# A change to a kernel

A Trainium2 kernel in raw Bass. Each change is traced through the code before it is run; then its result is given, and at the end why.

## The inputs

From the reference program:

~~~python
D_MODEL = 1024
BATCH = 1
SEQ = 256
DEPTH = 2
N_A_LAYERS = DEPTH // 2
N_B_LAYERS = DEPTH - N_A_LAYERS
HG_HEADS = 8
HG_DK = D_MODEL // HG_HEADS
HG_DV = D_MODEL // HG_HEADS
HG_CHUNK = 32
SW_Q_HEADS = 16
SW_KV_HEADS = 4
SW_HEAD_DIM = D_MODEL // SW_Q_HEADS
SW_GROUP = SW_Q_HEADS // SW_KV_HEADS
SW_WINDOW = 128
ROPE_THETA = 500000.0
ROPE_DIMS = SW_HEAD_DIM // 4
PEER_HEADS = 8
PEER_NKEYS = 128
PEER_EXPERTS = PEER_NKEYS * PEER_NKEYS
PEER_QDIM = 256
PEER_HALF = PEER_QDIM // 2
PEER_TOPK = 16
PEER_TOKEN_BLOCK = 128
DN_ALPHA = (2.0 * DEPTH) ** 0.25
DN_BETA = (8.0 * DEPTH) ** -0.25
LN_EPS = 1e-5
RMS_EPS = 1e-6
kernel_name = "yoco_hgrn2_swa_sink_peer_deepnorm"
F32 = jnp.float32
_drawn_inputs = setup_inputs
def setup_inputs(seed: int = 0) -> dict:
    key = jax.random.key(seed)
    ks = jax.random.split(key, 20)
    D = D_MODEL
    HGW = HG_HEADS * HG_DK
    nrm = jax.random.normal
    x = nrm(ks[0], (BATCH, SEQ, D), F32)
    positions = (jnp.arange(SEQ, dtype=jnp.int32)[None, :]
                 + jax.random.randint(ks[1], (BATCH, 1), 0, SEQ, dtype=jnp.int32))
    col_scale = jnp.concatenate([jnp.ones((2 * HGW,), F32), DN_BETA * jnp.ones((HGW,), F32),
                                 jnp.ones((HGW,), F32)]) * (D ** -0.5)
    hg_w_in = nrm(ks[2], (N_A_LAYERS, D, 4 * HGW), F32) * col_scale
    hg_lb = 0.1 * nrm(ks[3], (N_A_LAYERS + 1, HGW), F32)
    hg_norm_w = 1.0 + 0.02 * nrm(ks[4], (N_A_LAYERS, HG_HEADS * HG_DV), F32)
    hg_w_o = nrm(ks[5], (N_A_LAYERS, HG_HEADS * HG_DV, D), F32) * ((HG_HEADS * HG_DV) ** -0.5) * DN_BETA
    sw_w_q = nrm(ks[6], (N_B_LAYERS, D, SW_Q_HEADS * SW_HEAD_DIM), F32) * (D ** -0.5)
    sw_sinks = 0.5 * nrm(ks[7], (N_B_LAYERS, SW_Q_HEADS), F32)
    sw_w_o = nrm(ks[8], (N_B_LAYERS, SW_Q_HEADS * SW_HEAD_DIM, D), F32) * ((SW_Q_HEADS * SW_HEAD_DIM) ** -0.5) * DN_BETA
    kvw = SW_KV_HEADS * SW_HEAD_DIM
    w_kv = jnp.concatenate([nrm(ks[9], (D, kvw), F32) * (D ** -0.5),
                            nrm(ks[10], (D, kvw), F32) * (D ** -0.5) * DN_BETA], axis=1)
    peer_w_q = nrm(ks[11], (DEPTH, D, PEER_HEADS * PEER_QDIM), F32) * (D ** -0.5)
    peer_sub_keys = nrm(ks[12], (DEPTH, PEER_HEADS, 2, PEER_NKEYS, PEER_HALF), F32) * (PEER_HALF ** -0.5)
    peer_u = nrm(ks[13], (DEPTH, PEER_EXPERTS, D), F32) * (D ** -0.5)
    peer_v = nrm(ks[14], (DEPTH, PEER_EXPERTS, D), F32) * DN_BETA
    ln_mix_g = 1.0 + 0.02 * nrm(ks[15], (DEPTH, D), F32)
    ln_mix_b = 0.02 * nrm(ks[16], (DEPTH, D), F32)
    ln_ffn_g = 1.0 + 0.02 * nrm(ks[17], (DEPTH, D), F32)
    ln_ffn_b = 0.02 * nrm(ks[18], (DEPTH, D), F32)
    return {"x": x, "positions": positions, "hg_w_in": hg_w_in, "hg_lb": hg_lb,
            "hg_norm_w": hg_norm_w, "hg_w_o": hg_w_o, "sw_w_q": sw_w_q, "sw_sinks": sw_sinks,
            "sw_w_o": sw_w_o, "w_kv": w_kv, "peer_w_q": peer_w_q, "peer_sub_keys": peer_sub_keys,
            "peer_u": peer_u, "peer_v": peer_v, "ln_mix_g": ln_mix_g, "ln_mix_b": ln_mix_b,
            "ln_ffn_g": ln_ffn_g, "ln_ffn_b": ln_ffn_b}
def setup_inputs(seed=0):
    import zlib
    import numpy as np
    out = dict(_drawn_inputs(seed))
    spreads = {}
    factors = {'hg_lb': 2.963, 'sw_sinks': 29.238}
    for name, (base, spread) in spreads.items():
        noise = np.random.default_rng([zlib.crc32(name.encode()), seed]).standard_normal(out[name].shape)
        drawn = base * np.exp(spread * noise) if base else spread * noise
        out[name] = __import__('jax').numpy.asarray(drawn.astype(out[name].dtype))
    for name, factor in factors.items():
        out[name] = (out[name] * factor).astype(out[name].dtype)
    return out
~~~

## The kernel

This version passes the check below. Parts that the changes do not touch are left out, as marked.

~~~python
from contextlib import ExitStack
import numpy as np
import concourse.bass as bass
from concourse import mybir
F32 = mybir.dt.float32
F32R = mybir.dt.float32r
BF16 = mybir.dt.bfloat16
I32 = mybir.dt.int32
U32 = mybir.dt.uint32
ALU = mybir.AluOpType
ACT = mybir.ActivationFunctionType
AX = mybir.AxisListType.X
P = 128
D = 1024
SEQ = 256
TB = SEQ // P
DC = D // P
HEADS = 8
CHUNK = 32
NCH = SEQ // CHUNK
CPB = P // CHUNK
QH = 16
KVH = 4
GRP = QH // KVH
HD = D // QH
ROPE = HD // 4
HALF = ROPE // 2
THETA = 500000.0
TOPK = 16
NKEYS = 128
NHC = 2 * HEADS
DEPTH = 2
ALPHA = (2.0 * DEPTH) ** 0.25
LN_EPS = 1e-5
RMS_EPS = 1e-6
LOWEST = -3.0e38
TWO_PI = 6.283185307179586
# ... lines 38 to 40 left out
PI_IN = 3.1415925
ROUND = 12582912.0
UNIT = 1024
RAW = 4
RING = 4
AHEAD = 2
U_F = 0
U_Q = U_F + DC
U_I = U_Q + DC
U_G = U_I + DC
U_O0 = U_G + DC
U_PQ0 = U_O0 + DC
U_EARLY0 = U_PQ0 + NHC
U_KV = U_EARLY0 + 2 * NKEYS
U_WQ = U_KV + DC // 2
U_O1 = U_WQ + DC
U_PQ1 = U_O1 + DC
U_EARLY1 = U_PQ1 + NHC
N_UNITS = U_EARLY1 + 2 * NKEYS
EARLY = 24
EARLY_EXP = 4
TILES_LOOP = 4
TRIPS = (NKEYS - EARLY - 4) // TILES_LOOP
U_PQ = (U_PQ0, U_PQ1)
U_EARLY = (U_EARLY0, U_EARLY1)
U_DOWN = tuple(u + EARLY for u in U_EARLY)
U_REST = tuple(u + 2 * EARLY for u in U_EARLY)
U_END = tuple(u + 2 * NKEYS for u in U_EARLY)
OH = 8
QT = 512 // NKEYS
GATE_TRIPS = SEQ // (4 * QT)
STOP_UNITS = {1: U_PQ0 + 4, 2: U_KV + 4, 3: U_PQ1 + 4}
def head_at(j):
    return 2 * (j % 2) + j // 2
class Chain:
    def __init__(self, eng, sem):
        self.eng, self.sem, self.n, self.more = eng, sem, 0, 0
    def __call__(self, ins):
        self.n += 1
        ins.then_inc(self.sem, 1)
        self.eng.wait_ge(self.sem, self.n + self.more)
    def enter(self, i, per_trip):
        self.start, self.per_trip, self.more = self.n, per_trip, i * per_trip
    def leave(self, trips):
        assert self.n - self.start == self.per_trip, (self.n - self.start, self.per_trip)
        self.n, self.more = self.start + self.per_trip * trips, 0
def build(nc, xT, positions, stream, keys, lb, norm_w, sinks, ln, out, stages=99):
    with ExitStack() as ctx:
        def sb(name, shape, dt=F32):
            return ctx.enter_context(nc.sbuf_tensor(name, shape, dt))
        def sem(name):
            return ctx.enter_context(nc.semaphore(name))
# ... lines 93 to 110 left out
        def overlaid(*groups):
            sizes = []
            keep = {}
            for g in groups:
                inner = ExitStack()
                for name, shape, dt in g:
                    keep[name] = inner.enter_context(nc.sbuf_tensor(name, shape, dt))
                sizes.append(sum(int(np.prod(s[1:])) * (2 if dt == BF16 else 4) for _, s, dt in g))
                inner.close()
            ctx.enter_context(nc.sbuf_tensor(f"room_{groups[0][0][0]}", [P, max(sizes) // 4], F32))
            return keep
# ... lines 122 to 126 left out
        hi, lo, onehot2, weighted = his["hi"], los["lo"], his["onehot2"], los["weighted"]
# ... lines 128 to 134 left out
        big = overlaid(
            [("gates", [P, NKEYS, SEQ], F32)],
            [("fT", [P, HEADS, SEQ], F32), ("kT", [P, HEADS, SEQ], F32), ("decT", [P, HEADS, SEQ], F32),
             ("qT", [P, HEADS, SEQ], F32), ("klT", [P, HEADS, SEQ], F32), ("kl_row", [P, TB, D], F32),
             ("v_row", [P, TB, D], F32), ("g_row", [P, TB, D], F32), ("o_row", [P, TB, D], F32),
             ("state", [P, NCH, D], F32), ("att", [P, TB, D], F32), ("norm_t", [P, D], F32),
             ("first", [P, SEQ], F32), ("tmp", [P, SEQ], F32), ("mask_att", [P, P], I32),
             ("mask_first", [P, CHUNK], F32), ("lb_t", [P, 2, HEADS], F32), ("lb_m", [P, HEADS], F32),
             ("lb_f", [P, HEADS], F32), ("lb_1", [P, HEADS], F32), ("ssq", [P, TB, HEADS], F32),
# ... lines 144 to 166 left out
        B = type("Big", (), big)
        h_row, ln_par = B.h_row, B.ln_par
        acc = ctx.enter_context(nc.psum_tensor("acc", [P, TB, D], F32))
        wk = ctx.enter_context(nc.psum_tensor("wk", [P, 4, 512], F32))
        raw_in = [sem(f"raw_in{i}") for i in range(RAW)]
        hi_ready, lo_ready, unit_done = sem("hi_ready"), sem("lo_ready"), sem("unit_done")
# ... lines 173 to 190 left out
        q_ready, sc_ready, sc_copied, sc_done = (
            sem("q_ready"), sem("sc_ready"), sem("sc_copied"), sem("sc_done"))
        gate_in, gate_exp, choice_ready, choice_turned, choice_read = (
            sem("gate_in"), sem("gate_exp"), sem("choice_ready"), sem("choice_turned"), sem("choice_read"))
        onehot1_ready, onehot2_ready = sem("onehot1_ready"), sem("onehot2_ready")
        weighted_pool, weighted_act = sem("weighted_pool"), sem("weighted_act")
        gate_mm, gate_read, early_weighed = sem("gate_mm"), sem("gate_read"), sem("early_weighed")
        w_hi_ready = sem("w_hi_ready")
        act_ready, w_ready, tile_done = sem("act_ready"), sem("w_ready"), sem("tile_done")
        aq_read, akv_read, roped, a_turned, a_turn_read = (
            sem("aq_read"), sem("akv_read"), sem("roped"), sem("a_turned"), sem("a_turn_read"))
# ... lines 202 to 206 left out
        def split_hi(act, c, i=0):
            if type(i) is int and c + RING * i >= N_UNITS:
                return
            act.wait_ge(raw_in[c % RAW], 16 * (c // RAW + 1) + 16 * i)
            if type(i) is not int or c >= RING:
                act.wait_ge(unit_done, c - RING + 1 + RING * i)
            act.activation(hi[:, c % RING, :], raw[:, c % RAW, :], ACT.Copy).then_inc(hi_ready, 1)
        def split_lo(eng, c, i=0):
            if type(i) is int and c + RING * i >= N_UNITS:
                return
            eng.wait_ge(hi_ready, c + 1 + RING * i)
            eng.tensor_tensor(lo[:, c % RING, :], raw[:, c % RAW, :], hi[:, c % RING, :].bitcast(F32),
                              ALU.subtract).then_inc(lo_ready, 1)
        @block.sync
        def _(sp):
            n_units = N_UNITS if stages > 90 else STOP_UNITS.get(stages, N_UNITS)
            for c in range(RING):
                sp.dma_start(raw[:, c % RAW, :], stream[c]).then_inc(raw_in[c % RAW], 16)
                if c == 0:
                    xt_raw = B.o_row[:].rearrange("p a b -> p (a b)").rearrange("p (c t) -> p c t", c=DC)
                    for k in range(4):
                        sp.dma_start(xt_raw[:, 2 * k:2 * k + 2, :], xT[:, 2 * k:2 * k + 2, :]).then_inc(
                            xT_in[k], 16)
            with sp.Fori(1, n_units // RING) as i:
                for c in range(RING):
                    sp.wait_ge(lo_ready, c - RAW + 1 + RING * i)
# ... lines 233 to 238 left out
        def _(pool):
# ... lines 240 to 260 left out
                own(pool.memset(B.freq[:, k:k + 1], float(np.float32(THETA) ** np.float32(-2 * k / ROPE))))
            pool.memset(B.att[:], 0.0).then_inc(consts, 1)
            pool.wait_ge(lo_ready, U_Q + AHEAD)
            with pool.Fori(0, (U_O0 - U_Q) // RING) as i:
                for c in range(RING):
                    split_lo(pool, U_Q + AHEAD + c, i)
            def weigh_onehots(l):
                def step(c, i):
                    n = 4 * GATE_TRIPS * l + c
                    pool.wait_ge(onehot1_ready, 2 * GATE_TRIPS * l + c // 2 + 1 + 2 * i)
                    if n >= 4 or type(i) is not int:
                        pool.wait_ge(gate_mm, n - 3 + 4 * i)
                    gate = gateT[:, bass.ds(4 * QT * i + QT * c, QT)]
                    pool.tensor_tensor(
                        weighted[:, c],
                        onehot1[:, c // 2, :, c % 2 * QT:(c % 2 + 1) * QT].rearrange("p k t -> p t k"),
                        gate.unsqueeze(2).broadcast_to([P, QT, NKEYS]), ALU.mult).then_inc(
                        weighted_pool, 1)
                pool.wait_ge(choice_read, TB * (l + 1))
                for c in range(3):
                    step(c, 0)
                with pool.Fori(1, GATE_TRIPS) as i:
                    for c in range(3):
                        step(c, i)
            for k in range(min(2 * DEPTH, stages)):
                if k % 2 == 0:
                    pool.wait_ge(unit_done, (U_O0, U_O1)[k // 2] + 1)
                    pool.dma_start(B.keys_t[:], keys[k // 2]).then_inc(keys_in, 16)
                else:
                    pool.wait_ge(unit_done, U_END[k // 2] - 8)
                for a in range(2):
                    pool.dma_start(ln_par[:, a, :], ln[k, a:a + 1, :].rearrange("a d -> (a d)")
                                   .partition_broadcast(P)).then_inc(par_in, 16)
                if k % 2 == 0 and stages > k + 1:
                    pool.wait_ge(lo_ready, U_PQ[k // 2] + AHEAD)
                    with pool.Fori(0, (NHC + EARLY) // RING) as i:
                        for c in range(RING):
                            split_lo(pool, U_PQ[k // 2] + AHEAD + c, i)
                    weigh_onehots(k // 2)
                if k == 1 and stages > 2:
# ... lines 301 to 308 left out
        def _(pe):
            def col_unit(c, i, bank, parts=None):
                pe.wait_ge(lo_ready, c + 1 + RING * i)
                s = c % RING
                for dc in range(DC):
                    if parts is not None and dc % 2 == 0:
                        pe.wait_ge(parts, dc // 2 + 1)
                    wh, wl = hi[:, s, dc * P:(dc + 1) * P], lo[:, s, dc * P:(dc + 1) * P]
                    o = wk[:, bank, 0:SEQ]
                    pe.matmul(o, wh, hT_hi[:, dc, :], start=(dc == 0), stop=False)
                    pe.matmul(o, wh, hT_lo[:, dc, :], start=False, stop=False)
                    last = pe.matmul(o, wl, hT_hi[:, dc, :], start=False, stop=(dc == DC - 1))
                last.then_inc(unit_done, 1)
            def residual(tb):
                t = slice(tb * P, (tb + 1) * P)
                for dc in range(DC):
                    o = acc[:, tb, dc // 2 * 2 * P:(dc // 2 + 1) * 2 * P]
                    eye = ident_pad[:, 1 - dc % 2:3 - dc % 2, :].rearrange("p a b -> p (a b)")
                    pe.matmul(o, hT_hi[:, dc, t], eye, start=(dc % 4 == 0), stop=False,
                              skip_group_check=True)
                    pe.matmul(o, hT_lo[:, dc, t], eye, start=False, stop=False, skip_group_check=True)
            def row_unit(u, k, dsts, start=True, block0=None):
                pe.wait_ge(lo_ready, u + k + 1)
                s = (u + k) % RING
                for tb in range(TB):
                    for j in range(2):
# ... lines 335 to 340 left out
                        last = pe.matmul(dsts[tb], hl, wh, start=False, stop=(dc == DC - 1),
                                         skip_group_check=True)
                    if tb == 0 and block0 is not None:
                        last.then_inc(block0, 1)
                last.then_inc(unit_done, 1)
            def row_units(u, dsts, start=True, block0=None):
                for k in range(4):
                    row_unit(u, k, dsts, start, block0 if k == 3 else None)
            def turn(n, src, rows=None):
                for g in range(4):
                    tb, half = divmod(g, 2)
                    if half == 0 and rows is not None:
                        pe.wait_ge(row_ready, rows + tb + 1)
                    for b in range(4):
                        dc = 4 * half + b
                        last = pe.transpose(wk[:, g, b * P:(b + 1) * P], src[:, tb, dc * P:(dc + 1) * P],
                                            ident[:])
                    last.then_inc(turned, 1)
                pe.wait_ge(turn_lo, 4 * n + 4)
            def hgrn():
                for c in range(4):
                    col_unit(U_F + c, 0, c, xT_ready if c == 0 else None)
                with pe.Fori(1, 4) as i:
                    for c in range(4):
                        pe.wait_ge(proj_read, c - 3 + 4 * i)
                        col_unit(U_F + c, i, c)
                pe.wait_ge(proj_read, 2 * DC)
                for g in range(2):
# ... lines 369 to 385 left out
                def chunk_delta(c):
                    tb, r = c // CPB, slice(c % CPB * CHUNK, (c % CPB + 1) * CHUNK)
                    if c >= 2:
                        pe.wait_ge(state_ready, c - 1)
                    for h in range(HEADS):
                        f = slice(h * P, (h + 1) * P)
                        last = pe.matmul(wk[:, 2 * (c % 2) + h // 4, h % 4 * P:(h % 4 + 1) * P],
                                         B.kl_row[r, tb, f], B.v_row[r, tb, f], start=True, stop=True)
                    last.then_inc(delta, 1)
# ... lines 395 to 427 left out
            def scores(l, c, i):
                n = NHC * l + c
                pe.wait_ge(q_ready, n + 1 + 4 * i)
                if n >= 2 or type(i) is not int:
                    pe.wait_ge(sc_copied, n - 1 + 4 * i)
                key = B.keys_t[:, bass.ds(c + 4 * i, 1), :].rearrange("p o k -> p (o k)")
                for tb in range(TB):
                    t = slice(tb * P, (tb + 1) * P)
                    last = pe.matmul(wk[:, 2 + c % 2, t], B.q_t[:, c % 2, t], key, start=True, stop=True)
                last.then_inc(sc_ready, 1)
            def choice_step(l, c, i):
                n = NHC * l + c
                if n >= 2 or type(i) is not int:
                    pe.wait_ge(q_ready, n - 1 + 4 * i)
                col_unit(U_PQ[l] + c, i, c % 2)
                if c >= 1:
                    scores(l, c - 1, i)
            def peer(l):
                for c in range(4):
                    if c == 1:
                        pe.wait_ge(keys_in, 16 * (l + 1))
                    choice_step(l, c, 0)
                with pe.Fori(1, 4) as i:
                    for c in range(4):
                        if c == 0:
                            pe.wait_ge(q_ready, NHC * l - 1 + 4 * i)
                            col_unit(U_PQ[l], i, 0)
                            scores(l, 3, i - 1)
                        else:
                            choice_step(l, c, i)
                scores(l, 3, 3)
                for tb in range(TB):
                    residual(tb)
                pe.wait_ge(q_ready, NHC * (l + 1))
                pe.wait_ge(sc_copied, NHC * (l + 1))
                for c in range(4):
                    col_unit(U_EARLY[l] + c, 0, c)
                with pe.Fori(1, EARLY // 4) as i:
                    for c in range(4):
                        pe.wait_ge(act_ready, NKEYS * l + c - 3 + 4 * i)
                        col_unit(U_EARLY[l] + c, i, c)
                pe.wait_ge(act_ready, NKEYS * l + EARLY)
                for tb in range(TB):
                    pe.wait_ge(choice_ready, TB * l + tb + 1)
                    for a, src in enumerate((B.gate[:, tb].rearrange("p h k -> p (h k)"),
                                             B.key_sel[:, tb, 0, :], B.key_sel[:, tb, 1, :])):
                        last = pe.transpose(wk[:, tb, a * P:(a + 1) * P], src, ident[:])
                    last.then_inc(choice_turned, 1)
                def gate_step(c, i):
                    n = 4 * GATE_TRIPS * l + c
                    pe.wait_ge(onehot2_ready, 2 * GATE_TRIPS * l + c // 2 + 1 + 2 * i)
                    if c < 3:
                        pe.wait_ge(weighted_pool, 3 * GATE_TRIPS * l + c + 1 + 3 * i)
                    else:
                        pe.wait_ge(weighted_act, GATE_TRIPS * l + 1 + i)
                    if n >= 4 or type(i) is not int:
                        pe.wait_ge(gate_read, n - 3 + 4 * i)
                        pe.wait_ge(early_weighed, 2 * GATE_TRIPS * l + c // 2 - 1 + 2 * i)
                    for b in range(QT):
                        last = pe.matmul(wk[:, c, b * P:(b + 1) * P], onehot2[:, c // 2, c % 2 * QT + b, :],
                                         weighted[:, c, b, :], start=True, stop=True)
                    last.then_inc(gate_mm, 1)
                pe.wait_ge(choice_read, TB * (l + 1))
                for c in range(4):
                    gate_step(c, 0)
                with pe.Fori(1, GATE_TRIPS) as i:
                    for c in range(4):
                        gate_step(c, i)
                def down(c, i, n, slot, final=False):
                    pe.wait_ge(lo_ready, c + 1 + RING * i)
                    pe.wait_ge(w_ready, NKEYS * l + n + 1)
                    s = c % RING
                    for tb in range(TB):
                        wh, wl = w_hi[:, slot, tb * P:(tb + 1) * P], w_lo[:, slot, tb * P:(tb + 1) * P]
                        for half in range(2):
                            f = slice(half * 512, (half + 1) * 512)
                            pe.matmul(acc[:, tb, f], wh, hi[:, s, f], start=False, stop=False,
                                      skip_group_check=True)
                            pe.matmul(acc[:, tb, f], wh, lo[:, s, f], start=False, stop=False,
                                      skip_group_check=True)
                            last = pe.matmul(acc[:, tb, f], wl, hi[:, s, f], start=False, stop=final,
                                             skip_group_check=True)
                        if tb == 0 and final:
                            last.then_inc(sum_block0, 1)
                    last.then_inc(unit_done, 1)
                with pe.Fori(0, EARLY // 4) as i:
                    for c in range(4):
                        down(U_DOWN[l] + c, i, c + 4 * i, c % 2)
                u = U_REST[l]
                pe.wait_ge(gate_read, 4 * GATE_TRIPS * (l + 1))
                pe.wait_ge(early_weighed, 2 * GATE_TRIPS * (l + 1))
                col_unit(u, 0, EARLY % 4)
                col_unit(u + 1, 0, (EARLY + 1) % 4)
                down(u + 2, 0, EARLY, 0)
                with pe.Fori(0, TRIPS) as i:
                    for b in range(TILES_LOOP):
                        n = EARLY + 1 + b
                        c = u + 3 + 2 * b
                        pe.wait_ge(act_ready, NKEYS * l + n - 2 + 4 * i)
                        col_unit(c, 2 * i, (n + 1) % 4)
                        down(c + 1, 2 * i, n + 4 * i, n % 2)
                c = U_END[l] - 5
                for n in (NKEYS - 3, NKEYS - 2):
                    pe.wait_ge(act_ready, NKEYS * l + n - 2)
                    col_unit(c, 0, (n + 1) % 4)
                    down(c + 1, 0, n, n % 2)
                    c += 2
# ... lines 535 to 538 left out
                def turn_group(g, blocks):
                    bank = (g + 2) % 4
                    for b in range(4):
                        last = pe.transpose(wk[:, bank, b * P:(b + 1) * P], blocks[b], ident[:])
                    last.then_inc(a_turned, 1)
# ... lines 544 to 573 left out
                def value_step(n):
                    tb, kv = divmod(n, KVH)
                    pe.wait_ge(probs, n + 1)
                    parts = (0, 1) if tb else (1,)
                    if n >= 1:
                        pe.wait_ge(p_read, n)
                    for j in range(GRP):
                        for part in parts:
                            o = wk[:, j // 2, (j % 2 * 2 + part) * P:(j % 2 * 2 + part + 1) * P]
                            last = pe.transpose(o, B.prob[:, n % 2, j, part * P:(part + 1) * P], ident[:])
                    last.then_inc(p_turned, 1)
# ... lines 585 to 623 left out
        def _(act):
            own = Chain(act, act_own)
            def turn_step(n):
                for g in range(4):
                    tb, half = divmod(g, 2)
                    act.wait_ge(turned, 4 * n + g + 1)
                    act.activation(hT_hi[:, 4 * half:4 * half + 4, tb * P:(tb + 1) * P],
                                   wk[:, g, :].rearrange("p (b t) -> p b t", b=4),
                                   ACT.Copy).then_inc(turn_hi, 1)
            def norm_step(k):
                act.wait_ge(var_ready, k + 1)
                act.activation(rstd[:], rinv[:], ACT.Sqrt).then_inc(rstd_ready, 1)
            def hgrn():
# ... lines 637 to 643 left out
                for c in range(DC):
                    split_hi(act, U_F + c + AHEAD)
                    act.wait_ge(unit_done, U_F + c + 1)
                    act.activation(B.fT[:, c, :], wk[:, c % 4, 0:SEQ], ACT.Sigmoid).then_inc(proj_read, 1)
                act.wait_ge(lb_shift, 1)
                act.activation(B.lb_t[:], B.lb_t[:], ACT.Exp).then_inc(lb_exp, 1)
                with act.Fori(0, 2) as i:
                    for c in range(4):
                        split_hi(act, U_Q + c + AHEAD, i)
                        act.wait_ge(unit_done, U_Q + c + 1 + RING * i)
                        act.activation(B.qT[:, bass.ds(4 * i + c, 1), :].rearrange("p o t -> p (o t)"),
                                       wk[:, c, 0:SEQ], ACT.Silu).then_inc(proj_read, 1)
                for g in range(2):
                    for k in range(4):
                        split_hi(act, U_I + 4 * g + k + AHEAD)
                    act.wait_ge(unit_done, U_I + 4 * g + 4)
                    act.activation(B.v_row[:, :, g * 512:(g + 1) * 512], wk[:, 2 * g:2 * g + 2, :],
                                   ACT.Copy).then_inc(row_read, 1)
# ... lines 662 to 668 left out
                act.wait_ge(consts, 1)
                for a, scale in enumerate((0.0, 1.0, 0.0)):
                    last = act.activation(ident_pad[:, a, :], ident[:], ACT.Copy, scale=scale)
                last.then_inc(ident_ready, 1)
# ... lines 673 to 675 left out
                act.activation(cos_t[:], B.ang[:], ACT.Sin).then_inc(tables, 1)
                act.wait_ge(unit_done, U_G + 4)
                act.activation(B.g_row[:, :, 0:512], acc[:, :, 0:512], ACT.Silu).then_inc(row_read, 1)
                for k in range(2):
# ... lines 680 to 685 left out
                for tb in range(TB):
                    act.wait_ge(o_sq, tb + 1)
                    act.activation(B.ssq[:, tb, :], B.ssq[:, tb, :], ACT.Sqrt).then_inc(o_rms, 1)
                act.wait_ge(unit_done, U_G + 8)
                act.activation(B.g_row[:, :, 512:1024], wk[:, 0:2, :], ACT.Silu).then_inc(row_read, 1)
                turn_step(0)
# ... lines 692 to 695 left out
            def peer(l):
                def q_step(c, i):
                    n = NHC * l + c
                    act.wait_ge(unit_done, U_PQ[l] + c + 1 + RING * i)
                    if n >= 2 or type(i) is not int:
                        act.wait_ge(sc_ready, n - 1 + 4 * i)
                    act.activation(B.q_t[:, c % 2, :], wk[:, c % 2, 0:SEQ], ACT.Copy).then_inc(
                        q_ready, 1)
                def s_step(c, i):
                    n = NHC * l + c
                    act.wait_ge(sc_ready, n + 1 + 4 * i)
                    if n >= 2 or type(i) is not int:
                        act.wait_ge(sc_done, n - 1 + 4 * i)
                    act.activation(B.sc[:, c % 2].rearrange("p b k -> p (b k)"),
                                   wk[:, 2 + c % 2, 0:SEQ], ACT.Copy).then_inc(sc_copied, 1)
                for c in range(4):
                    split_hi(act, U_PQ[l] + c + AHEAD)
                    q_step(c, 0)
                    if c:
                        s_step(c - 1, 0)
                with act.Fori(1, 4) as i:
                    for c in range(4):
                        split_hi(act, U_PQ[l] + c + AHEAD, i)
                        if c == 0:
                            act.wait_ge(unit_done, U_PQ[l] + 1 + RING * i)
                            act.wait_ge(sc_ready, NHC * l - 1 + 4 * i)
                            act.activation(B.q_t[:, 0, :], wk[:, 0, 0:SEQ], ACT.Copy).then_inc(
                                q_ready, 1)
                            s_step(3, i - 1)
                        else:
                            q_step(c, i)
                            s_step(c - 1, i)
                s_step(3, 3)
                for tb, (first, last) in enumerate(((0, EARLY_EXP), (EARLY_EXP, EARLY // 4))):
                    with act.Fori(first, last) as i:
                        for c in range(4):
                            split_hi(act, U_EARLY[l] + c + AHEAD, i)
                            act.wait_ge(unit_done, U_EARLY[l] + c + 1 + RING * i)
                            act.activation(B.gates[:, bass.ds(4 * i + c, 1), :].rearrange(
                                "p o t -> p (o t)"), wk[:, c, 0:SEQ], ACT.Gelu).then_inc(act_ready, 1)
                    act.wait_ge(gate_in, TB * l + tb + 1)
                    act.activation(B.gate[:, tb], B.gate[:, tb], ACT.Exp).then_inc(gate_exp, 1)
                for tb in range(TB):
                    act.wait_ge(choice_turned, TB * l + tb + 1)
                    t = slice(tb * P, (tb + 1) * P)
                    act.activation(gateT[:, t], wk[:, tb, 0:P], ACT.Copy)
                    act.activation(key1T[:, t], wk[:, tb, P:2 * P], ACT.Copy)
                    act.activation(key2T[:, t], wk[:, tb, 2 * P:3 * P], ACT.Copy).then_inc(choice_read, 1)
                def gate_trip(i):
                    n = 4 * GATE_TRIPS * l
                    act.wait_ge(onehot1_ready, 2 * GATE_TRIPS * l + 2 + 2 * i)
                    if l > 0 or type(i) is not int:
                        act.wait_ge(gate_mm, n + 4 * i)
                    for b in range(QT):
                        last = act.activation(weighted[:, 3, b, :], onehot1[:, 1, :, QT + b], ACT.Copy,
                                              scale=gateT[:, bass.ds(4 * QT * i + 3 * QT + b, 1)])
                    last.then_inc(weighted_act, 1)
                    for c in range(4):
                        act.wait_ge(gate_mm, n + c + 1 + 4 * i)
                        act.activation(
                            B.gates[:, EARLY:, bass.ds(4 * QT * i + QT * c, QT)],
                            wk[:, c, :].rearrange("p (t k) -> p k t", t=QT)[:, EARLY:, :],
                            ACT.Copy).then_inc(gate_read, 1)
                gate_trip(0)
                with act.Fori(1, GATE_TRIPS) as i:
                    gate_trip(i)
                def gelu(n, i, c, ci):
                    act.wait_ge(unit_done, c + 1 + RING * ci)
                    act.wait_ge(w_ready, NKEYS * l + n - 1 + 4 * i)
                    act.activation(gelu_a[:, n % 2, :], wk[:, n % 4, 0:SEQ], ACT.Gelu).then_inc(
                        act_ready, 1)
                act.wait_ge(early_weighed, 2 * GATE_TRIPS * (l + 1))
                with act.Fori(0, EARLY // 4) as i:
                    for c in range(4):
                        act.wait_ge(unit_done, U_DOWN[l] + c - 1 + RING * i)
                        act.activation(w_hi[:, c % 2, :], B.gates[:, bass.ds(4 * i + c, 1), :].rearrange(
                            "p o t -> p (o t)"), ACT.Copy).then_inc(w_hi_ready, 1)
                        split_hi(act, U_DOWN[l] + c + AHEAD, i)
                u = U_REST[l]
                split_hi(act, u + 2)
                gelu(EARLY, 0, u, 0)
                split_hi(act, u + 3)
                split_hi(act, u + 4)
                with act.Fori(0, TRIPS) as i:
                    for b in range(TILES_LOOP):
                        n, c = EARLY + 1 + b, u + 3 + 2 * b
# ... lines 782 to 792 left out
            def attention():
                for u in range(U_KV, U_KV + 4):
                    split_hi(act, u + AHEAD)
                act.wait_ge(unit_done, U_KV + 4)
                act.activation(B.kv_row[:, :, 0, :], wk[:, 0:2, 0:KVH * HD], ACT.Copy)
                act.activation(B.kv_row[:, :, 1, :], wk[:, 0:2, KVH * HD:], ACT.Copy,
                               scale=1.0 / ALPHA).then_inc(akv_read, 1)
                for half in range(2):
                    for k in range(4):
                        split_hi(act, U_WQ + 4 * half + k + AHEAD)
                    act.wait_ge(unit_done, U_WQ + 4 * half + 4)
                    act.activation(B.q_row[:, :, half * 512:(half + 1) * 512],
                                   acc[:, half, :].rearrange("p (b f) -> p b f", b=TB),
# ... lines 806 to 819 left out
                for n in range(TB * KVH + 2):
# ... lines 821 to 831 left out
                    if n < TB * KVH:
                        first = 0 if n >= KVH else P
                        act.wait_ge(shifted, n + 1)
                        for j in range(GRP):
# ... lines 836 to 853 left out
        def _(dve):
            own = Chain(dve, dve_own)
            def turn_step(n):
                for g in range(4):
                    tb, half = divmod(g, 2)
                    t = slice(tb * P, (tb + 1) * P)
                    dve.wait_ge(turn_hi, 4 * n + g + 1)
                    dve.tensor_tensor(hT_lo[:, 4 * half:4 * half + 4, t],
                                      wk[:, g, :].rearrange("p (b t) -> p b t", b=4),
                                      hT_hi[:, 4 * half:4 * half + 4, t].bitcast(F32),
                                      ALU.subtract).then_inc(turn_lo, 1)
            def layer_norm(k, u_last, u_half=None):
                def half_stats(tb, half):
                    return dve.bn_stats(stats[:, tb, half, :], acc[:, tb, half * 512:(half + 1) * 512])
                if u_half is not None:
                    dve.wait_ge(unit_done, u_half + 1)
                    for tb in range(TB):
                        half_stats(tb, 0)
                for tb in range(TB):
                    if tb == 0:
                        dve.wait_ge(sum_block0, k + 1)
                    else:
                        dve.wait_ge(unit_done, u_last + 1)
                    if u_half is None:
                        half_stats(tb, 0)
# ... lines 879 to 945 left out
                    def chunks(ap):
                        return ap.rearrange("p (n s) -> p n s", s=CHUNK)
# ... lines 948 to 979 left out
                def weigh_gate(half):
                    f = slice(half * 512, (half + 1) * 512)
                    dve.wait_ge(row_read, 3 + half)
                    return dve.scalar_tensor_tensor(
                        B.g_row[:, :, f], B.g_row[:, :, f], 1.0 / ALPHA,
                        B.norm_t[:, f].unsqueeze(1).broadcast_to([P, TB, 512]), ALU.mult, ALU.mult)
# ... lines 986 to 1010 left out
            def peer(l):
# ... lines 1012 to 1055 left out
                    dve.tensor_tensor(B.gate[:, tb], B.top_s[:, tb],
                                      B.top_s[:, tb, :, 0:1].broadcast_to([P, HEADS, TOPK]),
                                      ALU.subtract).then_inc(gate_in, 1)
                    j = B.top_j[:, tb].rearrange("p h k -> p (h k)")
                    dve.tensor_scalar(B.j_int[:, 0, :], j, 4, None, ALU.logical_shift_right)
                    own(dve.tensor_scalar(B.j_int[:, 1, :], j, 15, None, ALU.bitwise_and))
                    own(dve.tensor_copy(B.j_f[:], B.j_int[:]))
                    i4 = B.idx[:, tb].rearrange("p (h c) k -> p h c k", c=2)
                    for c in range(2):
                        own(dve.tensor_tensor(
                            B.pick[:], iota[:, 0:TOPK].unsqueeze(1).broadcast_to([P, HEADS * TOPK, TOPK]),
                            B.j_f[:, c, :].unsqueeze(2).broadcast_to([P, HEADS * TOPK, TOPK]),
                            ALU.is_equal))
                        own(dve.tensor_tensor(
                            B.picked[:].rearrange("p (h k) a -> p h k a", h=HEADS),
                            B.pick[:].rearrange("p (h k) a -> p h k a", h=HEADS),
                            i4[:, :, c, :].unsqueeze(2).broadcast_to([P, HEADS, TOPK, TOPK]), ALU.mult))
                        own(dve.tensor_reduce(B.key_sel[:, tb, c, :], B.picked[:], AX, ALU.add))
                for tb in range(TB):
                    dve.wait_ge(gate_exp, TB * l + tb + 1)
                    own(dve.tensor_reduce(B.gsum[:, tb, :], B.gate[:, tb], AX, ALU.add))
                    own(dve.reciprocal(B.gsum[:, tb, :], B.gsum[:, tb, :]))
                    dve.scalar_tensor_tensor(B.gate[:, tb], B.gate[:, tb], 1.0 / ALPHA,
                                             B.gsum[:, tb, :].unsqueeze(2).broadcast_to([P, HEADS, TOPK]),
                                             ALU.mult, ALU.mult).then_inc(choice_ready, 1)
                dve.wait_ge(choice_read, TB * (l + 1))
                def weigh_early(c, i):
                    dve.wait_ge(gate_read, 4 * GATE_TRIPS * l + 2 * c + 2 + 4 * i)
                    t = bass.ds(4 * QT * i + 2 * QT * c, 2 * QT)
                    acts = B.gates[:, 0:EARLY, t]
                    dve.tensor_tensor(
                        acts, acts, wk[:, 2 * c:2 * c + 2, :].rearrange("p b (t k) -> p k (b t)", t=QT)[
                            :, 0:EARLY, :], ALU.mult).then_inc(early_weighed, 1)
                def onehot_step(c, i):
                    n = 4 * GATE_TRIPS * l + 2 * c
                    later = l > 0 or type(i) is not int
                    if later:
                        dve.wait_ge(weighted_pool, 3 * GATE_TRIPS * l - 1 + c + 3 * i)
                        if c == 1:
                            dve.wait_ge(weighted_act, GATE_TRIPS * l + i)
                    t = bass.ds(4 * QT * i + OH * c, OH)
                    dve.tensor_tensor(onehot1[:, c], iota_b[:],
                                      key1T[:, t].unsqueeze(1).broadcast_to([P, NKEYS, OH]),
                                      ALU.is_equal).then_inc(onehot1_ready, 1)
                    if later:
                        dve.wait_ge(gate_mm, n - 2 + 4 * i)
                    dve.tensor_tensor(onehot2[:, c], iota[:].unsqueeze(1).broadcast_to([P, OH, NKEYS]),
                                      key2T[:, t].unsqueeze(2).broadcast_to([P, OH, NKEYS]),
                                      ALU.is_equal).then_inc(onehot2_ready, 1)
                    if type(i) is not int:
                        weigh_early(c, i - 1)
                for c in range(2):
                    onehot_step(c, 0)
                with dve.Fori(1, GATE_TRIPS) as i:
                    for c in range(2):
                        onehot_step(c, i)
                for c in range(2):
                    weigh_early(c, GATE_TRIPS - 1)
                def weigh(n, i):
                    dve.wait_ge(act_ready, NKEYS * l + n + 1 + 4 * i)
                    dve.wait_ge(w_ready, NKEYS * l + n + 4 * i)
                    at = bass.ds(n + 4 * i, 1)
                    g = B.gates[:, at, :].rearrange("p o t -> p (o t)")
                    dve.tensor_tensor(w_full[:], gelu_a[:, n % 2, :], g, ALU.mult)
                    own(dve.tensor_tensor(w_hi[:, n % 2, :], gelu_a[:, n % 2, :], g, ALU.mult))
                    dve.tensor_tensor(w_lo[:, n % 2, :], w_full[:], w_hi[:, n % 2, :].bitcast(F32),
                                      ALU.subtract).then_inc(w_ready, 1)
                dve.wait_ge(lo_ready, U_DOWN[l] + AHEAD)
                with dve.Fori(0, EARLY // 4) as i:
                    for c in range(4):
                        dve.wait_ge(w_hi_ready, EARLY * l + c + 1 + 4 * i)
                        dve.tensor_tensor(w_lo[:, c % 2, :], B.gates[:, bass.ds(4 * i + c, 1), :].rearrange(
                            "p o t -> p (o t)"), w_hi[:, c % 2, :].bitcast(F32), ALU.subtract).then_inc(
                            w_ready, 1)
                        split_lo(dve, U_DOWN[l] + c + AHEAD, i)
                u = U_REST[l]
                split_lo(dve, u + 2)
                dve.wait_ge(unit_done, U_DOWN[l] + EARLY - 1)
                weigh(EARLY, 0)
                split_lo(dve, u + 3)
                split_lo(dve, u + 4)
                with dve.Fori(0, TRIPS) as i:
                    own.enter(i, TILES_LOOP)
                    for b in range(TILES_LOOP):
                        n, c = EARLY + 1 + b, u + 3 + 2 * b
                        dve.wait_ge(unit_done, c - 2 + 8 * i)
                        weigh(n, i)
                        split_lo(dve, c + 2, 2 * i)
# ... lines 1144 to 1146 left out
                for n in range(NKEYS - 3, NKEYS):
                    dve.wait_ge(unit_done, c - 2)
                    weigh(n, 0)
                    split_lo(dve, c + 2)
# ... lines 1151 to 1154 left out
            def attention():
                for u in range(U_KV, U_KV + 4):
                    split_lo(dve, u + AHEAD)
                def rope(v, tb):
                    n = v.shape[1]
                    c = cos_t[:, tb].unsqueeze(1).broadcast_to([P, n, HALF])
                    s = sin_t[:, tb].unsqueeze(1).broadcast_to([P, n, HALF])
                    a, b = v[:, :, 0:HALF], v[:, :, HALF:ROPE]
                    dve.tensor_tensor(B.rt[:, 0, 0:n, :], a, c, ALU.mult)
                    dve.tensor_tensor(B.rt[:, 1, 0:n, :], b, s, ALU.mult)
                    dve.tensor_tensor(B.rt[:, 2, 0:n, :], b, c, ALU.mult)
                    own(dve.tensor_tensor(B.rt[:, 3, 0:n, :], a, s, ALU.mult))
                    dve.tensor_tensor(a, B.rt[:, 0, 0:n, :], B.rt[:, 1, 0:n, :], ALU.subtract)
                    return dve.tensor_tensor(b, B.rt[:, 2, 0:n, :], B.rt[:, 3, 0:n, :], ALU.add)
# ... lines 1169 to 1185 left out
                def normalize(n):
                    tb, kv = divmod(n, KVH)
                    dve.wait_ge(a_out, n + 1)
                    dve.tensor_tensor(
                        B.ao_row[:, tb, kv * GRP * HD:(kv + 1) * GRP * HD].rearrange(
                            "p (a b d) -> p a b d", a=2, b=2),
                        wk[:, 2 + n % 2, 0:GRP * HD].rearrange(
                            "p (a b d) -> p a b d", a=2, b=2),
                        B.rnorm[:, n % 2, :].rearrange("p (b a) -> p a b", b=2).unsqueeze(3).broadcast_to(
                            [P, 2, 2, HD]), ALU.mult).then_inc(a_norm, 1)
                dve.wait_ge(consts, 2)
                for n in range(TB * KVH + 2):
                    if n < TB * KVH:
                        tb, kv = divmod(n, KVH)
                        s, first = n % 2, (0 if tb else P)
                        dve.wait_ge(logits, n + 1)
                        if n >= 2:
# ... lines 1203 to 1236 left out
def col_blocks(w):
    return w.reshape(DC, P, -1, P).transpose(2, 1, 0, 3).reshape(-1, P, UNIT)
def row_blocks(w):
    return w.reshape(DC // 2, 2, P, -1, 512).transpose(3, 0, 2, 1, 4).reshape(-1, P, UNIT)
def peer_units(w_q, u_tab, v_tab):
    up = u_tab.reshape(NKEYS, P, DC, P).transpose(0, 3, 2, 1).reshape(NKEYS, P, UNIT)
    down = v_tab.reshape(NKEYS, P, D)
    rest = np.empty((2 * (NKEYS - EARLY), P, UNIT), up.dtype)
    rest[0] = up[EARLY]
    rest[1:-1:2] = up[EARLY + 1:]
    rest[2::2] = down[EARLY:-1]
    rest[-1] = down[-1]
    return [col_blocks(w_q), up[:EARLY], down[:EARLY], rest]
def kernel(x, positions, hg_w_in, hg_lb, hg_norm_w, hg_w_o, sw_w_q, sw_sinks, sw_w_o, w_kv, peer_w_q,
# ... lines 1251 to 1274 left out
    args = [nc.dram_tensor(k, a.shape, mybir.dt.from_np(a.dtype), kind="ExternalInput").ap()
            for k, a in arrays.items()]
    out = nc.dram_tensor("out_dram", (P, TB, D), F32, kind="ExternalOutput").ap()
# ... lines 1278 to 1281 left out
~~~

## The check

Each version is built for the chip and then run in the instruction-level simulator with its race detector on. The run must end, and the outputs must be finite and agree with the reference within bounds. A version can fail by a data race, a semaphore race, a deadlock, NaN or inf, wrong values, a read of memory that it has not written, or a refusal by the build. The simulator fills memory that was never written with NaN and refuses most reads of bytes that still belong to an earlier tile.

## Change 1, to the kernel above

~~~diff
--- before.py
+++ after.py
@@ -58,7 +58,8 @@
 U_EARLY1 = U_PQ1 + NHC
 N_UNITS = U_EARLY1 + 2 * NKEYS
 EARLY = 24
-EARLY_EXP = 4
+EARLY_EXP = 3
+EARLY_TURN = 5
 TILES_LOOP = 4
 TRIPS = (NKEYS - EARLY - 4) // TILES_LOOP
 U_PQ = (U_PQ0, U_PQ1)
@@ -276,10 +277,15 @@
                         onehot1[:, c // 2, :, c % 2 * QT:(c % 2 + 1) * QT].rearrange("p k t -> p t k"),
                         gate.unsqueeze(2).broadcast_to([P, QT, NKEYS]), ALU.mult).then_inc(
                         weighted_pool, 1)
-                pool.wait_ge(choice_read, TB * (l + 1))
+                pool.wait_ge(choice_read, TB * l + 1)
+                pool.wait_ge(unit_done, U_DOWN[l])
                 for c in range(3):
                     step(c, 0)
-                with pool.Fori(1, GATE_TRIPS) as i:
+                with pool.Fori(1, GATE_TRIPS // TB) as i:
+                    for c in range(3):
+                        step(c, i)
+                pool.wait_ge(choice_read, TB * l + 2)
+                with pool.Fori(GATE_TRIPS // TB, GATE_TRIPS) as i:
                     for c in range(3):
                         step(c, i)
             for k in range(min(2 * DEPTH, stages)):
@@ -462,17 +468,26 @@
                 pe.wait_ge(sc_copied, NHC * (l + 1))
                 for c in range(4):
                     col_unit(U_EARLY[l] + c, 0, c)
-                with pe.Fori(1, EARLY // 4) as i:
+                with pe.Fori(1, EARLY_TURN) as i:
                     for c in range(4):
                         pe.wait_ge(act_ready, NKEYS * l + c - 3 + 4 * i)
                         col_unit(U_EARLY[l] + c, i, c)
-                pe.wait_ge(act_ready, NKEYS * l + EARLY)
-                for tb in range(TB):
+                def turn_choice(tb):
                     pe.wait_ge(choice_ready, TB * l + tb + 1)
                     for a, src in enumerate((B.gate[:, tb].rearrange("p h k -> p (h k)"),
                                              B.key_sel[:, tb, 0, :], B.key_sel[:, tb, 1, :])):
                         last = pe.transpose(wk[:, tb, a * P:(a + 1) * P], src, ident[:])
                     last.then_inc(choice_turned, 1)
+                pe.wait_ge(act_ready, NKEYS * l + 4 * EARLY_TURN - 3)
+                turn_choice(0)
+                with pe.Fori(EARLY_TURN, EARLY // 4) as i:
+                    for c in range(4):
+                        if c == 0:
+                            pe.wait_ge(choice_read, TB * l + 1)
+                        pe.wait_ge(act_ready, NKEYS * l + c - 3 + 4 * i)
+                        col_unit(U_EARLY[l] + c, i, c)
+                pe.wait_ge(act_ready, NKEYS * l + EARLY)
+                turn_choice(1)
                 def gate_step(c, i):
                     n = 4 * GATE_TRIPS * l + c
                     pe.wait_ge(onehot2_ready, 2 * GATE_TRIPS * l + c // 2 + 1 + 2 * i)
@@ -487,8 +502,9 @@
                         last = pe.matmul(wk[:, c, b * P:(b + 1) * P], onehot2[:, c // 2, c % 2 * QT + b, :],
                                          weighted[:, c, b, :], start=True, stop=True)
                     last.then_inc(gate_mm, 1)
-                pe.wait_ge(choice_read, TB * (l + 1))
                 for c in range(4):
+                    if c == 1:
+                        pe.wait_ge(choice_read, TB * (l + 1))
                     gate_step(c, 0)
                 with pe.Fori(1, GATE_TRIPS) as i:
                     for c in range(4):
@@ -726,21 +742,29 @@
                             q_step(c, i)
                             s_step(c - 1, i)
                 s_step(3, 3)
-                for tb, (first, last) in enumerate(((0, EARLY_EXP), (EARLY_EXP, EARLY // 4))):
+                def early_acts(first, last):
                     with act.Fori(first, last) as i:
                         for c in range(4):
                             split_hi(act, U_EARLY[l] + c + AHEAD, i)
                             act.wait_ge(unit_done, U_EARLY[l] + c + 1 + RING * i)
                             act.activation(B.gates[:, bass.ds(4 * i + c, 1), :].rearrange(
                                 "p o t -> p (o t)"), wk[:, c, 0:SEQ], ACT.Gelu).then_inc(act_ready, 1)
+                def gate_exps(tb):
                     act.wait_ge(gate_in, TB * l + tb + 1)
                     act.activation(B.gate[:, tb], B.gate[:, tb], ACT.Exp).then_inc(gate_exp, 1)
-                for tb in range(TB):
+                def copy_choice(tb):
                     act.wait_ge(choice_turned, TB * l + tb + 1)
                     t = slice(tb * P, (tb + 1) * P)
                     act.activation(gateT[:, t], wk[:, tb, 0:P], ACT.Copy)
                     act.activation(key1T[:, t], wk[:, tb, P:2 * P], ACT.Copy)
                     act.activation(key2T[:, t], wk[:, tb, 2 * P:3 * P], ACT.Copy).then_inc(choice_read, 1)
+                early_acts(0, EARLY_EXP)
+                gate_exps(0)
+                early_acts(EARLY_EXP, EARLY_TURN)
+                copy_choice(0)
+                gate_exps(1)
+                early_acts(EARLY_TURN, EARLY // 4)
+                copy_choice(1)
                 def gate_trip(i):
                     n = 4 * GATE_TRIPS * l
                     act.wait_ge(onehot1_ready, 2 * GATE_TRIPS * l + 2 + 2 * i)
@@ -1071,14 +1095,12 @@
                             B.pick[:].rearrange("p (h k) a -> p h k a", h=HEADS),
                             i4[:, :, c, :].unsqueeze(2).broadcast_to([P, HEADS, TOPK, TOPK]), ALU.mult))
                         own(dve.tensor_reduce(B.key_sel[:, tb, c, :], B.picked[:], AX, ALU.add))
-                for tb in range(TB):
                     dve.wait_ge(gate_exp, TB * l + tb + 1)
                     own(dve.tensor_reduce(B.gsum[:, tb, :], B.gate[:, tb], AX, ALU.add))
                     own(dve.reciprocal(B.gsum[:, tb, :], B.gsum[:, tb, :]))
                     dve.scalar_tensor_tensor(B.gate[:, tb], B.gate[:, tb], 1.0 / ALPHA,
                                              B.gsum[:, tb, :].unsqueeze(2).broadcast_to([P, HEADS, TOPK]),
                                              ALU.mult, ALU.mult).then_inc(choice_ready, 1)
-                dve.wait_ge(choice_read, TB * (l + 1))
                 def weigh_early(c, i):
                     dve.wait_ge(gate_read, 4 * GATE_TRIPS * l + 2 * c + 2 + 4 * i)
                     t = bass.ds(4 * QT * i + 2 * QT * c, 2 * QT)
@@ -1088,8 +1110,7 @@
                             :, 0:EARLY, :], ALU.mult).then_inc(early_weighed, 1)
                 def onehot_step(c, i):
                     n = 4 * GATE_TRIPS * l + 2 * c
-                    later = l > 0 or type(i) is not int
-                    if later:
+                    if l > 0 or type(i) is not int:
                         dve.wait_ge(weighted_pool, 3 * GATE_TRIPS * l - 1 + c + 3 * i)
                         if c == 1:
                             dve.wait_ge(weighted_act, GATE_TRIPS * l + i)
@@ -1097,16 +1118,23 @@
                     dve.tensor_tensor(onehot1[:, c], iota_b[:],
                                       key1T[:, t].unsqueeze(1).broadcast_to([P, NKEYS, OH]),
                                       ALU.is_equal).then_inc(onehot1_ready, 1)
-                    if later:
+                    if type(i) is not int:
                         dve.wait_ge(gate_mm, n - 2 + 4 * i)
+                    elif c == 0:
+                        dve.wait_ge(unit_done, U_DOWN[l])
                     dve.tensor_tensor(onehot2[:, c], iota[:].unsqueeze(1).broadcast_to([P, OH, NKEYS]),
                                       key2T[:, t].unsqueeze(2).broadcast_to([P, OH, NKEYS]),
                                       ALU.is_equal).then_inc(onehot2_ready, 1)
                     if type(i) is not int:
                         weigh_early(c, i - 1)
+                dve.wait_ge(choice_read, TB * l + 1)
                 for c in range(2):
                     onehot_step(c, 0)
-                with dve.Fori(1, GATE_TRIPS) as i:
+                with dve.Fori(1, GATE_TRIPS // TB) as i:
+                    for c in range(2):
+                        onehot_step(c, i)
+                dve.wait_ge(choice_read, TB * l + 2)
+                with dve.Fori(GATE_TRIPS // TB, GATE_TRIPS) as i:
                     for c in range(2):
                         onehot_step(c, i)
                 for c in range(2):
~~~

### Trace

1. The diff, hunk by hunk.
- Constants: `EARLY_EXP` goes 4 to 3 and `EARLY_TURN = 5` is new.
- Pool `weigh_onehots`: waits on `choice_read` TB*l+1 and `unit_done` U_DOWN[l]. The loop splits at GATE_TRIPS // TB with a second `choice_read` wait.
- PE `peer`: early units split at trip 5. `turn_choice(0)` (bank 0) moves between them and `turn_choice(1)` (bank 1) after them.
- PE gate steps: the `choice_read` wait moves to c == 1.
- ACT: the order becomes acts 0-11, exp 0, acts 12-19, copy 0, exp 1, acts 20-23, copy 1.
- DVE: the gate sums move into the per-block loop. The `choice_read` wait is split, and the `gate_mm` wait at trip 0 becomes `unit_done` U_DOWN[l].

2. Constants. TB = 2, so GATE_TRIPS = 256/16 = 16 and the split is at trip 8. EARLY // 4 = 6, so the PE loops are Fori(1,5) and Fori(5,6), with trip 0 unrolled: units 0-3, 4-19, 20-23. ACT runs 0-2, 3-4 and 5. All 24 tiles are covered once on both engines, and `act_ready` still rises by 24.

3. Can `turn_choice(0)` overwrite bank 0 before its unit is read? PE waits `act_ready` NKEYS*l+17. Increment 17 is tile 16, the last unit in bank 0 (16 % 4 = 0). Tiles 17-19 use banks 1-3, which the transposes leave alone. Three 128-column transposes fill columns 0-383 of bank 0. Closed by `4 * EARLY_TURN - 3`.

4. Can unit 20 overwrite the turned choice? In the one trip i = 5, c = 0 waits `choice_read` TB*l+1 before `col_unit` writes bank 0, and `act_ready` 17. ACT increments `choice_read` on the third copy, and the Trainium skill's PSUM page gives ScalarE a strict FIFO. Units 21, 22 and 23 wait `act_ready` 18, 19 and 20, which free banks 1, 2 and 3. `turn_choice(1)` follows `act_ready` 24, so bank 1 has been read.

5. Does the first gate step hit bank 0 or 1 too early? `gate_step(0, 0)` no longer waits for both copies. Bank 0 last held unit 20, whose read is within `act_ready` 24. ACT's second copy reads bank 1, a different bank. c == 1 then waits `choice_read` TB*(l+1) before writing bank 1. No collision.

6. Is there a waiting cycle? DVE block 0 raises `gate_in`, builds `key_sel`, then waits `gate_exp` 1. ACT reaches that exp after tiles 0-11, which need PE, Pool's `lo` and ACT's own `hi`, not DVE. ACT then does tiles 12-19 and waits `choice_turned` 1. PE gives that after units up to 19 and `choice_ready` 1, which DVE raises after exp 0.
ACT next waits `gate_in` 2. DVE gets there after block 0 without needing anything further of ACT. Meanwhile PE may run units 20 and 21, since ACT split up to U_EARLY+19+2 = 21; units 22 and 23 get theirs in the last ACT trip. DVE's wait for `unit_done` U_DOWN comes after `choice_ready` 2, and Pool's after its splits through U_DOWN+1. PE can finish unit 23 without either. `turn_choice(1)` then finds `choice_ready` 2. The chain ends.

7. `onehot2` comes from `his` and `weighted` from `los`, so they lie over the `hi` and `lo` rings; the exact placement is in lines left out. Units U_DOWN and U_DOWN+1 are already split in slots 0 and 1 (U_DOWN = 80 and 372, both 0 mod 4), as before the change. What changed is when overlay writes begin, relative to units still being read.
Pool waits `unit_done` U_DOWN before any `weighted` write; DVE waits it at c == 0 before `onehot2`, and c == 1 follows in program order. `unit_done` = U_DOWN counts units 0 to U_DOWN-1, so all up units have been read. ACT's `weighted[:, 3]` follows its own wait for unit 23. The reuse is closed on all three writers.

8. The dropped `gate_mm` wait for l = 1 at trip 0: may PE still be reading layer 0's `onehot2`? The new wait is `unit_done` 372. The Trainium skill's TensorE page states that matmuls start and complete in program order, and layer 0's gate matmuls come long before unit 371. The wait covers them. `onehot1` keeps its `weighted_pool` and `weighted_act` waits: at l = 1, c = 0 it waits for 47, which includes Pool's last c = 0 and c = 1 reads (46, 47).

9. Are block 1 columns read before they are copied? Trips 0-7 on DVE cover tokens 16i+8c to +7: at i = 7, c = 1 that is 120-127. Pool's last before the split is i = 7, c = 2: 120-123. Both then wait `choice_read` TB*l+2, and i = 8 starts at token 128.
ACT's scale reads gateT columns 16i+12 to 16i+15. Trip 0 waits `onehot1_ready` 2, which follows DVE's `choice_read` 1. Trip 8 waits 18, which DVE raises only after `choice_read` 2. ACT's own writes are therefore complete and ordered at each read.

10. DVE sums moved inside the block loop: `key_sel` ends with `own(...)`, so both halves have landed before the reduction is issued. `gate_exp` tb+1 orders ACT's in-place exp before the reduction. The reduction and reciprocal are each owned. The final product increments `choice_ready`, on which PE's transpose waits. Block 1 touches `[:, 1]` of these buffers, and the shared `pick`, `picked`, `j_f` were owned in block 0. The beginning of the loop is left out.

11. The `gates` area lies over the scratch. Do the early tiles write sooner than before? Tiles 12-15 now come after `gate_in` 1 rather than before, and 20-23 after `gate_in` 2; nothing writes sooner. Gate copies into `gates[:, EARLY:]` follow ACT's wait for `choice_turned` 2, so both transposes have read their sources and DVE has finished with the scratch.

12. What is earlier than before: `gateT`, `key1T`, `key2T` block 0, before PE runs up units 20-23, and `onehot1`, while those units may run. Their declarations are among lines left out; the printed lines show no other user of their bytes in that window. `early_weighed` and `gate_read` counts stay 32 and 64 per layer. `choice_read` has one incrementing engine, so no ambiguous wait appears. Operands are the same instructions as before.

13. Forecast: no fault was found. The riskiest new access is the overlay write of `onehot2` and `weighted` while early units may still be read, and `unit_done` U_DOWN[l] closes it on DVE and on Pool. The remaining doubt is the hidden placement of `onehot1` and the transposed choice buffers. A pass is expected.

Verdict before the run: it passes the check (chance of passing: 83 in 100).

### Result

The version passed the check.

## Why change 1 passed

A near version failed with a data race:

~~~text
RaceCondition: Single-core race (core 0)
WRITE(onehot2) without proper synchronization with prior op READ(hi) which is Pool instruction #91, but this WRITE is only synchronized with Pool instructions through #88.
Prior Instruction I-192 :  PL TensorTensor wait:S[hi_ready]>=R[Pool_tmp_189] out=[dt.float32r@lo_set+2048:[[4096, 128], [1, 1024]]] in=[dt.float32@raw_set+2048:[[4096, 128], [1, 1024]], dt.float32@hi_set+2048:[[4096, 128], [1, 1024]]] op=AluOpType.subtract  update:S[lo_ready]++1
[cut]
~~~

From that version to this one:

~~~diff
--- before.py
+++ after.py
@@ -279,4 +279,5 @@
                         weighted_pool, 1)
                 pool.wait_ge(choice_read, TB * l + 1)
+                pool.wait_ge(unit_done, U_DOWN[l])
                 for c in range(3):
                     step(c, 0)
@@ -1110,6 +1111,5 @@
                 def onehot_step(c, i):
                     n = 4 * GATE_TRIPS * l + 2 * c
-                    later = l > 0 or type(i) is not int
-                    if later:
+                    if l > 0 or type(i) is not int:
                         dve.wait_ge(weighted_pool, 3 * GATE_TRIPS * l - 1 + c + 3 * i)
                         if c == 1:
@@ -1119,6 +1119,8 @@
                                       key1T[:, t].unsqueeze(1).broadcast_to([P, NKEYS, OH]),
                                       ALU.is_equal).then_inc(onehot1_ready, 1)
-                    if later:
+                    if type(i) is not int:
                         dve.wait_ge(gate_mm, n - 2 + 4 * i)
+                    elif c == 0:
+                        dve.wait_ge(unit_done, U_DOWN[l])
                     dve.tensor_tensor(onehot2[:, c], iota[:].unsqueeze(1).broadcast_to([P, OH, NKEYS]),
                                       key2T[:, t].unsqueeze(2).broadcast_to([P, OH, NKEYS]),
~~~

By its printed indexing `onehot2` holds 2 x 8 x 128 = 2048 elements a partition; its declaration is left out, and at four bytes each they fill two of the four 1024-word `hi` slots. The message puts the earlier read at `hi_set+2048`, slot 2.

Before the change DVE waited `choice_read` TB*(l+1), which followed PE's wait for `act_ready` EARLY, so all 24 up units were finished. Now it enters after `choice_read` TB*l+1, which follows unit 19 only. Units 20 to 23 may still be split by Pool and read by PE, and 22 and 23 lie in slots 2 and 3.

The near version shows this. At l = 0, trip 0, `if later:` put no wait before the `onehot2` write. The checker found it ordered with Pool through #88 but not #91, a `split_lo` of slot 2. Early units 19 (slot 3) and 22 (slot 2), three apart, fit those numbers; that pairing is likely, as the message names no unit.

`dve.wait_ge(unit_done, U_DOWN[l])` closes it: 80 or 372 means PE finished unit 23, each `col_unit` having waited `lo_ready`, which Pool's subtract raises. The same wait on Pool guards `weighted` over `lo`; no message shows that pair without it. The rule, an overlay write must be ordered after earlier reads of its bytes, comes from the message.

The trace in hindsight. The forecast was right. Step 7 decided it: it took `onehot2` and `weighted` to lie over the rings and closed the reuse with `unit_done` U_DOWN = 80 and 372 on Pool and DVE, and with ACT's own wait for unit 23. It did not name Pool's `split_lo` read of `hi`, the read in the message; `unit_done` covers that through `lo_ready`. The slot placement was left out there, and the message now supplies slot 2 for the conflicting read. The recounts of step 3 (17), step 8 (46, 47) and step 9 (tokens 120 to 127, wait 18) hold. Steps 10 and 12 rested partly on left-out lines; the run shows, for the simulator, that the placement of `onehot1`, `gateT`, `key1T` and `key2T` makes no race. A chip run is not run.

To carry over. When a wait is weakened so that work may start before a ring's last units are consumed, check each first write into a buffer laid over that ring for a wait that covers the last units' readers, including the engine that splits them.
